# A change to a kernel

A Trainium2 kernel in raw Bass. Each change is traced through the code before it is run; then its result is given, and at the end why.

## The inputs

From the reference program:

~~~python
D_MODEL = 1024
BATCH = 1
SEQ = 1024
DEPTH = 1
CHUNK = 64
EPS = 1e-6
D_MIX = D_MODEL
SB_HEADS = 8
SB_HEAD_DIM = 64
SB_WIDTH = SB_HEADS * SB_HEAD_DIM
SB_QBLOCK = 128
GDN_HEADS = 4
GDN_HEAD_DIM = 128
GDN_WIDTH = GDN_HEADS * GDN_HEAD_DIM
CONV_WIDTH = 4
SB_QKV_COLS = 3 * SB_WIDTH
GDN_QKV_COLS = 3 * GDN_WIDTH
GDN_GATE_COLS = GDN_WIDTH
IN_COLS = SB_QKV_COLS + GDN_QKV_COLS + GDN_GATE_COLS + 2 * GDN_HEADS
PEER_HEADS = 8
N_KEYS = 128
N_EXPERTS = N_KEYS * N_KEYS
PEER_TOPK = 16
PEER_QDIM = 256
PEER_HALF = PEER_QDIM // 2
PEER_TOKEN_BLOCK = 128
kernel_name = "hybrid_sbattn_gdn_peer_layer"
_drawn_inputs = setup_inputs
def setup_inputs(seed: int = 0) -> dict:
    key = jax.random.key(seed)
    ks = jax.random.split(key, 18)
    f32 = jnp.float32
    nrm = lambda k, shape, sc: jax.random.normal(k, shape, f32) * sc
    dt = jnp.exp(jax.random.uniform(ks[8], (DEPTH, GDN_HEADS), f32, np.log(1e-3), np.log(1e-1)))
    return {
        "x": jax.random.normal(ks[0], (BATCH, SEQ, D_MODEL), f32),
        "norm1_w": 1.0 + nrm(ks[1], (DEPTH, D_MODEL), 0.02),
        "w_in": nrm(ks[2], (DEPTH, D_MODEL, IN_COLS), D_MODEL ** -0.5),
        "sb_q_norm_w": 1.0 + nrm(ks[3], (DEPTH, SB_HEAD_DIM), 0.02),
        "sb_k_norm_w": 1.0 + nrm(ks[4], (DEPTH, SB_HEAD_DIM), 0.02),
        "sb_out_norm_w": 1.0 + nrm(ks[5], (DEPTH, SB_WIDTH), 0.02),
        "gdn_conv_w": nrm(ks[6], (DEPTH, CONV_WIDTH, GDN_QKV_COLS), CONV_WIDTH ** -0.5),
        "gdn_a_log": jnp.log(jax.random.uniform(ks[7], (DEPTH, GDN_HEADS), f32, 1.0, 16.0)),
        "gdn_dt_bias": dt + jnp.log(-jnp.expm1(-dt)),
        "gdn_out_norm_w": 1.0 + nrm(ks[9], (DEPTH, GDN_HEAD_DIM), 0.02),
        "w_out": nrm(ks[10], (DEPTH, D_MIX, D_MODEL), D_MIX ** -0.5),
        "norm2_w": 1.0 + nrm(ks[11], (DEPTH, D_MODEL), 0.02),
        "peer_w_q": nrm(ks[12], (DEPTH, D_MODEL, PEER_HEADS * PEER_QDIM), D_MODEL ** -0.5),
        "peer_sub_keys_1": nrm(ks[13], (DEPTH, PEER_HEADS, N_KEYS, PEER_HALF), PEER_HALF ** -0.5),
        "peer_sub_keys_2": nrm(ks[14], (DEPTH, PEER_HEADS, N_KEYS, PEER_HALF), PEER_HALF ** -0.5),
        "peer_u": nrm(ks[15], (DEPTH, N_EXPERTS, D_MODEL), D_MODEL ** -0.5),
        "peer_v": nrm(ks[16], (DEPTH, N_EXPERTS, D_MODEL), PEER_TOPK ** -0.5),
    }
def setup_inputs(seed=0):
    import zlib
    import numpy as np
    out = dict(_drawn_inputs(seed))
    spreads = {}
    factors = {'sb_q_norm_w': 5.4,
     'sb_k_norm_w': 6.286,
     'sb_out_norm_w': 10.346,
     'gdn_out_norm_w': 15.937,
     'norm2_w': 13.164}
    for name, (base, spread) in spreads.items():
        noise = np.random.default_rng([zlib.crc32(name.encode()), seed]).standard_normal(out[name].shape)
        drawn = base * np.exp(spread * noise) if base else spread * noise
        out[name] = __import__('jax').numpy.asarray(drawn.astype(out[name].dtype))
    for name, factor in factors.items():
        out[name] = (out[name] * factor).astype(out[name].dtype)
    return out
~~~

## The kernel

This version passes the check below. Parts that the changes do not touch are left out, as marked.

~~~python
import math
from contextlib import ExitStack
import concourse.bass as bass
from concourse import mybir
F32 = mybir.dt.float32
BF16 = mybir.dt.bfloat16
U32 = mybir.dt.uint32
ALU = mybir.AluOpType
ACT = mybir.ActivationFunctionType
AX = mybir.AxisListType
P = 128
S, D = 1024, 1024
NB = S // P
KC = D // P
SBH, SBD = 8, 64
GH, GD = 4, 128
CHUNK = 64
TAPS = 4
SBW, GW = SBH * SBD, GH * GD
COL_SV = 2 * SBW
COL_G = 3 * SBW
COL_GATE = COL_G + 3 * GW
COL_AB = COL_GATE + GW
INC = COL_AB + 2 * GH
PH, NK, TOPK = 8, 128, 16
SLOTS = PH * TOPK
GS = 4
NG = SLOTS // GS
EPS = 1e-6
HALF = 512
NEG = -1e30
BIG = 3e38
GELU_C = 0.044715
GELU_S = math.sqrt(2.0 / math.pi)
CH = []
for _c in range(8):
    CH.append(("g", _c, COL_G + _c * P))
    CH.append(("s", _c, _c * P))
for _c in range(4):
    CH.append(("v", _c, COL_G + (8 + _c) * P))
NCH = len(CH)
def conv_count(n):
    return sum(k in "gv" for k, _, _ in CH[:n + 1])
def norm_count(n):
    return sum(k in "gs" for k, _, _ in CH[:n + 1])
def needs_tokens(n):
    return CH[n][0] == "v" or (CH[n][0] == "g" and CH[n][1] >= GH)
def token_count(n):
    return sum(needs_tokens(m) for m in range(n + 1))
def hybrid_layer_kernel(nc, x, norm1_w, w_in, sb_q_norm_w, sb_k_norm_w, sb_out_norm_w, gdn_conv_w,
                        gdn_a_log, gdn_dt_bias, gdn_out_norm_w, w_out, norm2_w, peer_w_q,
                        peer_sub_keys_1, peer_sub_keys_2, peer_u, peer_v, out):
    x_blk = x[0].rearrange("(n p) d -> n p d", p=P)
    out_blk = out[0].rearrange("(n p) d -> n p d", p=P)
    u_rows, v_rows = peer_u[0], peer_v[0]
    def scratch(name, shape):
        return nc.dram_tensor(name, shape, F32, kind="Internal").ap()
# ... lines 58 to 66 left out
    d_subT = scratch("d_subT", (P, 2 * PH, NK))
    d_h = scratch("d_h", (NB, P, D))
    ctx = ExitStack()
    with ctx:
        def sb(name, shape, dt=F32):
            return ctx.enter_context(nc.sbuf_tensor(name, shape, dt))
        def sem(name):
            return ctx.enter_context(nc.semaphore(name))
# ... lines 75 to 89 left out
        work = sb("work", [P, 20160])
# ... lines 91 to 103 left out
        zz = ctx.enter_context(nc.psum_tensor("zz", [P, 2 * HALF], F32))
        rr = ctx.enter_context(nc.psum_tensor("rr", [P, 2 * HALF], F32))
        ox = ctx.enter_context(nc.psum_tensor("ox", [P, 2 * HALF], F32))
        va = ctx.enter_context(nc.psum_tensor("va", [P, 2 * HALF], F32))
        def bank(t, n):
            return t[:, n * HALF:(n + 1) * HALF]
        w_in_sb = weights[:, :].rearrange("p (k n) -> p k n", k=KC)
        xT = work[:, 0:KC * S].rearrange("p (k t) -> p k t", k=KC)
        x_all = work[:, 8192:8192 + NB * D].rearrange("p (n d) -> p n d", n=NB)
        sub_in = work[:, 16384:16384 + PH * NK].rearrange("p (h k) -> p h k", h=PH)
        sub_out = work[:, 17408:17408 + PH * NK].rearrange("p (h k) -> p h k", h=PH)
        vec_rows = work[:, 18432:18560]
        A0 = 8192
        def tile_a(n):
            return work[:, A0 + n * 512:A0 + (n + 1) * 512]
        s_ring = [tile_a(n) for n in range(6)]
        e_ring = [tile_a(6 + n) for n in range(2)]
# ... lines 121 to 126 left out
        hist = work[:, A0 + 11280:A0 + 11280 + 36].rearrange("p (c k) -> p c k", c=12)
# ... lines 128 to 130 left out
        stage_x = [work[:, A0 + n * 1024:A0 + (n + 1) * 1024].rearrange("p (k t) -> p k t", k=KC) for n in range(2)]
# ... lines 132 to 145 left out
        y_buf = work[:, 18944:18944 + D]
        def T(n, m=1):
            return work[:, n * 512:(n + m) * 512]
        def heads(ap, h):
            return ap.rearrange("p (h c) -> p h c", h=h)
# ... lines 151 to 154 left out
        W = 8
# ... lines 156 to 187 left out
        ss8, ms8, y8, a8, r8 = (sm[:, 120 + 8 * n:128 + 8 * n] for n in range(5))
# ... lines 189 to 194 left out
        w_in_landed = [sem(f"w_in_landed{k}") for k in range(KC)]
        w_in_scaled = sem("w_in_scaled")
        w_in_scaled_act = sem("w_in_scaled_act")
        x_landed = [sem(f"x_landed{n}") for n in range(2)]
        x_squared, x_meaned, x_seeded, x_scaled = sem("x_squared"), sem("x_meaned"), sem("x_seeded"), sem("x_scaled")
        x_turned, xT_act, xT_dve = sem("x_turned"), sem("xT_act"), sem("xT_dve")
        sub_landed, sub_turned, sub_copied, sub_stored = (sem("sub_landed"), sem("sub_turned"),
                                                          sem("sub_copied"), sem("sub_stored"))
        projected, evacuated, convolved, exp_done = sem("projected"), sem("evacuated"), sem("convolved"), sem("exp_done")
        silu_done, squared, summed, seeded, normed = (sem("silu_done"), sem("squared"), sem("summed"),
                                                      sem("seeded"), sem("normed"))
        turned, turned_copied = sem("turned"), sem("turned_copied")
        o_stored = [sem(f"o_stored{n}") for n in range(4)]
        tok_stored = [sem(f"tok_stored{n}") for n in range(2)]
        x_staged, tok_projected = sem("x_staged"), sem("tok_projected")
        v_copied, gate_exp, gate_done, ab_sum, ab_exp, ab_done = (sem("v_copied"), sem("gate_exp"), sem("gate_done"),
                                                                   sem("ab_sum"), sem("ab_exp"), sem("ab_done"))
# ... lines 212 to 247 left out
        dotted = sem("dotted")
# ... lines 249 to 253 left out
        R_OUT, R_CONV, R_GOUT, R_Q, R_K = 8, 12, 60, 61, 62
# ... lines 255 to 263 left out
        block = ctx.enter_context(nc.Block())
        def known(e):
            e.wait_ge(consts, 1)
        def settled(e, value):
            if not isinstance(value, int):
                value = e.snap(value)
                e.compute_val(value)
            return value
        def steps_before(b):
            return b * (b + 1) // 2
        def py_loop(e, b, body):
            for t in range(1, b + 1):
                body(t)
        def fori_loop(e, b, body):
            with e.Fori(1, b + 1) as t:
                body(t)
        @block.sync
        def _(sp):
            for n in range(2):
                sp.dma_start(x_all[:, 4 * n:4 * n + 4, :],
                             x_blk[4 * n:4 * n + 4].rearrange("n p d -> p n d")).then_inc(x_landed[n], 16)
            sp.wait_ge(vec_clear, 1)
            for dst, src in vec_loads:
                sp.dma_start(dst, src).then_inc(consts_loaded, 16)
            for n, keys in enumerate((peer_sub_keys_1, peer_sub_keys_2)):
                if n:
                    sp.wait_ge(sub_turned, 1)
                sp.dma_start(sub_in, keys[0].rearrange("h k d -> k h d")).then_inc(sub_landed, 16)
                sp.wait_ge(sub_copied, n + 1)
                sp.dma_start(d_subT.rearrange("p (h c) k -> p h c k", c=2)[:, :, n, :], sub_out).then_inc(sub_stored, 16)
                sp.wait_ge(sub_stored, 16 * (n + 1))
            with sp.Fori(0, 2) as half:
                for n in range(NCH + 2):
                    m = n - 2
                    if m >= 0 and needs_tokens(m):
                        t = token_count(m) - 1
                        dst = d_gv if CH[m][0] == "v" else d_gk
# ... lines 301 to 303 left out
                    if n < NCH and CH[n][0] != "v":
                        kind, c, _ = CH[n]
                        dst = {("g", 0): d_gqT, ("g", 1): d_gkT, ("s", 0): d_qT, ("s", 1): d_kT}[kind, c // 4]
                        sp.wait_ge(normed, NCH * half + n + 1)
                        sp.dma_start(dst[bass.ds(half * 4, 4), :, c % 4, :].rearrange("b p t -> p b t"),
                                     o_ring[n % 4].rearrange("p (b t) -> p b t", b=4)).then_inc(o_stored[n % 4], 16)
            with sp.Fori(0, NB // 2) as pr:
                a0 = pr * 2
                for p in range(2):
                    sp.wait_ge(v_copied, a0 + p + 1)
                    sp.dma_start(d_v[a0 + p], v_out[p]).then_inc(a2_stored[p], 16)
                    sp.wait_ge(gate_done, a0 + p + 1)
                    sp.dma_start(d_gate[a0 + p], g_out[p]).then_inc(a2_stored[p], 16)
                    sp.wait_ge(ab_done, a0 + p + 1)
                    sp.dma_start(d_ab[a0 + p], ab_out[p]).then_inc(a2_stored[p], 16)
            for n in range(4):
                sp.wait_ge(o_stored[n], 16 * 8)
            for n in range(2):
                sp.wait_ge(tok_stored[n], 16 * 8)
                sp.wait_ge(a2_stored[n], 16 * 12)
            def key_block(t, j):
                sp.wait_ge(z_done[0], t)
                sp.wait_ge(z_done[1], t)
                sp.dma_start(kTj, d_kT[j].rearrange("p h c -> p (h c)")).then_inc(k_landed, 16)
                sp.wait_ge(pv_done[0], t)
                sp.wait_ge(pv_done[1], t)
                sp.dma_start(vj, d_v[j]).then_inc(vj_landed, 16)
            def mix_loads(b):
                t0 = steps_before(b)
                count = settled(sp, b)
                known(sp)
                sp.wait_ge(mix_done, count)
                sp.wait_ge(sc_done, 4 * b)
                for dst, src in ((ab_in[:, :], d_ab), (gkT, d_gkT), (gqT, d_gqT), (gk, d_gk), (gv, d_gv)):
# ... lines 338 to 343 left out
            def mix_tail(b):
                t1 = steps_before(b + 1)
                sp.wait_ge(z_done[0], t1)
                sp.wait_ge(z_done[1], t1)
                sp.dma_start(x_in, x_blk[b]).then_inc(xb_landed, 16)
                sp.wait_ge(mix_done, b + 1)
                sp.dma_start(T(0, 4), d_subT.rearrange("p h k -> p (h k)")).then_inc(sub_in_b, 16)
                sp.wait_ge(h_done, b + 1)
                sp.dma_start(d_h[b], h_sb).then_inc(h_stored, 16)
            def h_reload(n):
                sp.dma_start(y_buf, d_h[n]).then_inc(h_back, 16)
            def y_store(n):
                sp.wait_ge(y_done, n + 1)
                sp.dma_start(out_blk[n], y_buf).then_inc(y_stored, 16)
            def key_blocks(b, t0, loop):
                loop(sp, b, lambda t: key_block(t0 + t, b - t if isinstance(b, int) else nc.s_assert_within(
                    b - t, 0, NB - 1, skip_runtime_bounds_check_because="t runs from 1 to b")))
            def iteration(i, loop):
                key_blocks(i, steps_before(i), loop)
                mix_tail(i)
                if not isinstance(i, int) or i < NB - 1:
                    mix_loads(i + 1)
            mix_loads(0)
            sp.wait_ge(tok_projected, NB)
            sp.dma_start(w_out_sb, w_out[0].rearrange("(k p) n -> p k n", p=P)).then_inc(wout_landed, 16)
            sp.dma_start(w_q_sb, peer_w_q[0].rearrange("(k p) n -> p k n", p=P)).then_inc(wq_landed, 16)
# ... lines 370 to 391 left out
        def _(pool):
# ... lines 393 to 409 left out
            def select(m, op, base, pattern, cm, fill=0.0):
                return g.affine_select(out=m, in_=m, compare_op=op, fill=fill, base=base, pattern=pattern,
                                       channel_multiplier=cm)
# ... lines 413 to 432 left out
            def gathers(i, do_u, do_v):
# ... lines 434 to 440 left out
                if do_u:
                    if do_v:
                        mv.then_inc(idx_step, 1)
                        count = settled(pool, i - 1)
                        known(pool)
                        pool.wait_ge(idx_step, count)
                    else:
                        known(pool)
# ... lines 449 to 452 left out
                with pool.Fori(0, NG // 2) as pr:
                    g0 = pr * 2
                    for p in range(2):
# ... lines 456 to 462 left out
                        for k in range(GS):
                            if do_u:
                                count = settled(pool, GS * (NG * (i - 1) + gg) + k + 1)
                                known(pool)
                                pool.wait_ge(dotted, count)
                                nc.gpsimd.indirect_dma_start(
                                    u_ring[:, k, :], None, u_rows,
                                    bass.IndirectOffsetOnAxis(stage_u[p][:, k:k + 1], 0)).then_inc(u_landed[k], 16)
                            if do_v:
                                count = settled(pool, GS * (NG * (i - 2) + gg) + k + 1)
                                known(pool)
                                pool.wait_ge(v_used, count)
                                nc.gpsimd.indirect_dma_start(
                                    v_ring[:, k, :], None, v_rows,
                                    bass.IndirectOffsetOnAxis(stage_v[p][:, k:k + 1], 0)).then_inc(v_landed[k], 16)
            gathers(1, True, False)
            with pool.Fori(2, NB) as i:
                gathers(i, True, True)
            gathers(NB, True, True)
            gathers(NB + 1, False, True)
        @block.scalar
        def _(act):
            a = nc.scalar
            for k in range(KC):
                act.dma_start(w_in_sb[:, k, :], w_in[0, k * P:(k + 1) * P, :]).then_inc(w_in_landed[k], 16)
            act.preload_act_table_set("natural_log_exp_and_others")
            for n in range(NB):
                if n % 4 == 0:
                    act.wait_ge(x_landed[n // 4], 16)
                if n:
                    act.drain()
                a.activation(y_buf, x_all[:, n, :], ACT.Square, accum_out=ss8[:, n:n + 1])
            act.drain()
            a.activation(y8[:, 0:1], ss8[:, 0:1], ACT.Copy).then_inc(x_squared, 1)
            act.wait_ge(x_meaned, 1)
            a.activation(y8, ms8, ACT.Ln)
            act.drain()
            a.activation(y8, y8, ACT.Exp, scale=-0.5).then_inc(x_seeded, 1)
            act.wait_ge(consts_loaded, 16 * len(vec_loads))
            a.activation(a_neg[:, :], a_neg[:, :], ACT.Exp).then_inc(vec_consts, 1)
            for n in range(NB):
                act.wait_ge(x_turned, n + 1)
                a.activation(xT[:, 0:4, n * P:(n + 1) * P], heads(bank(zz if n % 2 == 0 else rr, 0), 4),
                             ACT.Copy).then_inc(xT_act, 1)
            for n in range(2):
                act.wait_ge(sub_turned, n + 1)
                if n:
                    act.wait_ge(sub_stored, 16)
                a.activation(sub_out, heads(ox[:, :], PH), ACT.Copy).then_inc(sub_copied, 1)
            act.wait_ge(vecs_ready, 1)
            for k in range(1, KC, 2):
                act.wait_ge(w_in_landed[k], 16)
                a.activation(w_in_sb[:, k, :], w_in_sb[:, k, :], ACT.Copy, scale=n1w[:, k:k + 1]).then_inc(w_in_scaled_act, 1)
            with act.Fori(0, 2) as half:
                for n in range(NCH + 8):
                    if n < NCH:
                        act.wait_ge(projected, NCH * half + n + 1)
                        if CH[n][0] == "s":
                            if n >= 6:
                                act.wait_ge(normed, NCH * half + n - 5)
                            a.activation(s_ring[n % 6], mm_bank[n % 2], ACT.Copy).then_inc(evacuated, 1)
                        else:
                            c = conv_count(n) - 1
                            if c >= 2:
                                act.wait_ge(convolved, 12 * half + c - 1)
                            a.activation(cb[c % 2][:, 3:515], mm_bank[n % 2], ACT.Copy).then_inc(evacuated, 1)
                    m = n - 1
                    if 0 <= m < NCH and CH[m][0] != "s":
# ... lines 531 to 534 left out
                    if 0 <= m < NCH and CH[m][0] != "v":
# ... lines 536 to 540 left out
                        if c >= 2:
                            act.wait_ge(summed, 16 * half + c - 1)
                        a.activation(sq_ring[c % 2], s_ring[m % 6], ACT.Square).then_inc(squared, 1)
                    m = n - 4
                    if 0 <= m < NCH and CH[m][0] != "v":
                        c = norm_count(m) - 1
                        act.wait_ge(summed, 16 * half + c + 1)
                        if c >= 2:
                            act.wait_ge(normed, NCH * half + m - 1)
                        a.activation(y_ring[c % 2], ss_bank[c % 3], ACT.Ln, bias=EPS)
                        act.drain()
                        a.activation(y_ring[c % 2], y_ring[c % 2], ACT.Exp, scale=-0.5).then_inc(seeded, 1)
                    m = n - 7
                    if 0 <= m < NCH and needs_tokens(m):
                        t = token_count(m) - 1
                        act.wait_ge(turned, 8 * half + t + 1)
                        if t >= 2:
                            act.wait_ge(tok_stored[t % 2], 16 * (4 * half + t // 2))
                        a.activation(tok_ring[t % 2], tr_bank[t % 2], ACT.Copy).then_inc(turned_copied, 1)
                all_normed, all_stored = settled(act, NCH * half + NCH), settled(act, 64 * half + 64)
                known(act)
                act.wait_ge(normed, all_normed)
                for n in range(2):
                    act.wait_ge(tok_stored[n], all_stored)
            for n in range(4):
                act.wait_ge(o_stored[n], 16 * 8)
            with act.Fori(0, NB // 2) as pr:
                a0 = pr * 2
                for p in range(2):
                    a.activation(stage_x[p], xT[:, :, bass.ds((a0 + p) * P, P)], ACT.Copy).then_inc(x_staged, 1)
                for p in range(2):
                    act.wait_ge(tok_projected, a0 + p + 1)
                    a.activation(v_out[p], av_bank[p], ACT.Copy).then_inc(v_copied, 1)
                    a.activation(g_exp[p], ag_bank[p], ACT.Exp, scale=-1.0)
                    a.activation(ab_e[p][:, 4:8], ab_bank[p][:, 4:8], ACT.Exp, scale=-1.0).then_inc(gate_exp, 1)
                    act.wait_ge(ab_sum, a0 + p + 1)
                    a.activation(ab_e[p][:, 0:4], ab_e[p][:, 0:4], ACT.Exp)
                    act.drain()
                    a.activation(ab_e[p][:, 0:4], ab_e[p][:, 0:4], ACT.Ln, bias=1.0).then_inc(ab_exp, 1)
                after = settled(act, 24 * a0 + 48)
                known(act)
                for p in range(2):
                    act.wait_ge(a2_stored[p], after)
            def fill(i, g, v):
                if not v:
                    return
                for k in range(GS):
                    n = GS * (NG * (i - 2) + g) + k + 1
                    act.wait_ge(v_used, n)
                    known(act)
                    a.activation(diag[:, k, :], ident[:, :], ACT.Copy,
                                 scale=act_w[:, bass.ds(g * GS + k, 1)]).then_inc(diag_done, 1)
            def seed(y, ms, s):
                a.activation(y, ms, ACT.Ln)
                act.drain()
                a.activation(y, y, ACT.Exp, scale=-0.5).then_inc(s, 1)
            def mixing(b, i, v, loop):
# ... lines 598 to 601 left out
                act.wait_ge(spread_done, b + 1)
                a.activation(t_qd, bank(zz, 0), ACT.Exp).then_inc(qd_exp, 1)
                act.wait_ge(decay_arg, b + 1)
                a.activation(t_dt, t_dt, ACT.Exp).then_inc(decay_exp, 1)
                act.wait_ge(tt_turned, b + 1)
                a.activation(t_T, bank(ox, 1), ACT.Copy).then_inc(tt_copied, 1)
                fill(i, 1, v)
                for lv in range(1, 6):
                    act.wait_ge(p_done, 5 * b + lv)
                    a.activation(t_p, bank(zz, 0), ACT.Copy).then_inc(p_copied, 1)
                    fill(i, 1 + lv, v)
                act.wait_ge(uw_done, b + 1)
                a.activation(t_u, bank(rr, 1), ACT.Copy)
                a.activation(t_wT, bank(ox, 1), ACT.Copy).then_inc(uw_copied, 1)
                fill(i, 7, v)
                fill(i, 8, v)
                act.wait_ge(og_done, b + 1)
                a.activation(mix[:, 512:1024], bank(ox, 0), ACT.Copy).then_inc(og_copied, 1)
                def key_step(t, g):
                    fill(i, g, v)
                    for hg in range(2):
                        act.wait_ge(z_done[hg], t + 1)
                        a.activation(att_l[hg], bank(zz, hg), ACT.Abs)
                        act.drain()
                        a.activation(att_l[hg], att_l[hg], ACT.Exp, scale=-1.0)
                        act.drain()
                        a.activation(att_l[hg], att_l[hg], ACT.Ln, bias=1.0).then_inc(l_done[hg], 1)
                    for hg in range(2):
                        act.wait_ge(arg_done[hg], t + 1)
                        a.activation(att_u[hg], att_u[hg], ACT.Exp).then_inc(w_done[hg], 1)
# ... lines 632 to 659 left out
                for q in range(4):
                    act.wait_ge(sc_done, 4 * b + q + 1)
                    a.activation(sc[:, 2 * q:2 * q + 2, :, :],
                                 bank(zz if q < 2 else rr, q % 2).rearrange("p (h c k) -> p h c k", h=2, c=2),
                                 ACT.Copy).then_inc(sc_copied, 1)
                for q in range(7):
                    fill(i, g + 7 + q, v)
# ... lines 667 to 669 left out
            def ending(i, u):
                if u:
                    act.wait_ge(gelu_arg, i)
                    a.activation(gelu_t[:, :], gelu_t[:, :], ACT.Exp, scale=-2.0 * GELU_S).then_inc(gelu_exp, 1)
            def rest_groups(i, g, v):
                with act.Fori(g, NG) as gg:
                    fill(i, gg, v)
# ... lines 677 to 690 left out
        def _(dve):
            v = nc.vector
            def spread(ap, h, n):
                return ap.unsqueeze(2).to_broadcast([P, h, n])
            def every(ap, h):
                return ap.unsqueeze(1).to_broadcast([P, h, ap.shape[1]])
            def newton(r, y, ms, a):
                v.tensor_tensor(a, y, y, ALU.mult)
                dve.drain()
                v.tensor_tensor(a, a, ms, ALU.mult)
                dve.drain()
                v.scalar_tensor_tensor(r, a, -3.0, y, ALU.add, ALU.mult)
                dve.drain()
            def one_over_one_plus(e):
                v.tensor_scalar(e, e, 1.0, BIG, ALU.add, ALU.min)
                dve.drain()
                v.reciprocal(e, e)
                dve.drain()
            v.memset(vec_rows, 0.0).then_inc(vec_clear, 1)
            dve.wait_ge(x_squared, 1)
            v.memset(hist, 0.0).then_inc(dotted, GS)
            v.tensor_scalar(ms8, ss8, 1.0 / D, EPS, ALU.mult, ALU.add).then_inc(x_meaned, 1)
            dve.wait_ge(x_seeded, 1)
            newton(r8, y8, ms8, a8)
            for n in range(NB):
                v.tensor_scalar(x_all[:, n, :], x_all[:, n, :], r8[:, n:n + 1], -0.5, ALU.mult, ALU.mult).then_inc(x_scaled, 1)
            for n in range(NB):
                dve.wait_ge(x_turned, n + 1)
                v.tensor_copy(xT[:, 4:8, n * P:(n + 1) * P], heads(bank(zz if n % 2 == 0 else rr, 1), 4)).then_inc(xT_dve, 1)
            dve.wait_ge(vec_turned, 1)
            v.tensor_copy(vecs[:, :], bank(va, 1)[:, 0:P])
            dve.drain()
            v.tensor_scalar(vecs[:, R_Q:R_Q + 1], vecs[:, R_Q:R_Q + 1], -0.5 * SBD ** -0.5, None, ALU.mult)
            v.tensor_scalar(vecs[:, R_K:R_K + 1], vecs[:, R_K:R_K + 1], -0.5, None, ALU.mult).then_inc(vecs_ready, 1)
            for k in range(0, KC, 2):
                dve.wait_ge(w_in_landed[k], 16)
                v.tensor_scalar(w_in_sb[:, k, :], w_in_sb[:, k, :], n1w[:, k:k + 1], None, ALU.mult).then_inc(w_in_scaled, 1)
            dve.wait_ge(sub_stored, 32)
            with dve.Fori(0, 2) as half:
                for n in range(NCH + 8):
                    if n < NCH and CH[n][0] != "s":
                        c = conv_count(n) - 1
                        w = [R_CONV + 12 * k + CH[n][1] + (8 if CH[n][0] == "v" else 0) for k in range(TAPS)]
                        dve.wait_ge(evacuated, NCH * half + n + 1)
                        v.tensor_copy(cb[c % 2][:, 0:3], hist[:, c, :])
                        dve.drain()
# ... lines 737 to 750 left out
                    if 0 <= m < NCH:
# ... lines 752 to 759 left out
                            v.scalar_tensor_tensor(t1, ss_bank[c % 3], EPS, t0, ALU.add, ALU.mult)
                            dve.drain()
                            v.scalar_tensor_tensor(t0, t1, -3.0, y, ALU.add, ALU.mult)
                            scale = (vecs[:, R_Q + ck // 4:R_Q + ck // 4 + 1] if kind == "s"
                                     else -0.5 * (GD ** -0.5 if ck < GH else 1.0))
                        dve.drain()
                        if m >= 4:
                            dve.wait_ge(o_stored[m % 4], 16 * (4 * half + m // 4))
                        if m >= 4 and needs_tokens(m - 4):
                            dve.wait_ge(turned, 8 * half + token_count(m - 4))
                        if kind != "v":
                            v.scalar_tensor_tensor(o_ring[m % 4], s_ring[m % 6], scale, t0, ALU.mult, ALU.mult).then_inc(normed, 1)
                        else:
                            v.tensor_copy(o_ring[m % 4], s_ring[m % 6]).then_inc(normed, 1)
                all_stored, all_turned = settled(dve, 64 * half + 64), settled(dve, 8 * half + 8)
                known(dve)
                for n in range(4):
                    dve.wait_ge(o_stored[n], all_stored)
                dve.wait_ge(turned, all_turned)
            dve.wait_ge(vec_consts, 1)
            dve.wait_ge(turned_copied, 16)
            with dve.Fori(0, NB // 2) as pr:
                a0 = pr * 2
                for p in range(2):
                    dve.wait_ge(gate_exp, a0 + p + 1)
                    v.tensor_tensor(ab_y[p], ab_bank[p][:, 0:4], dt_b[:, :], ALU.add)
                    dve.drain()
                    v.scalar_tensor_tensor(ab_e[p][:, 0:4], ab_y[p], -1.0, ab_y[p], ALU.mult, ALU.min).then_inc(ab_sum, 1)
                    one_over_one_plus(g_exp[p])
                    v.tensor_tensor(g_out[p], ag_bank[p], g_exp[p], ALU.mult).then_inc(gate_done, 1)
                    dve.wait_ge(ab_exp, a0 + p + 1)
                    v.scalar_tensor_tensor(ab_out[p][:, 0:4], ab_y[p], 0.0, ab_e[p][:, 0:4], ALU.max, ALU.add)
                    one_over_one_plus(ab_e[p][:, 4:8])
                    v.tensor_copy(ab_out[p][:, 4:8], ab_e[p][:, 4:8])
                    v.scalar_tensor_tensor(ab_out[p][:, 0:4], ab_out[p][:, 0:4], -1.0, a_neg[:, :], ALU.mult, ALU.mult).then_inc(ab_done, 1)
                after = settled(dve, 24 * a0 + 48)
                known(dve)
                for p in range(2):
                    dve.wait_ge(a2_stored[p], after)
            v.memset(g_sel, 0.0)
            dve.drain()
            def fill(i, g, u, slots=range(GS)):
                if not u:
                    return
                for k in slots:
                    dve.wait_ge(u_landed[k], 16 * (NG * (i - 1) + g + 1))
                    v.scalar_tensor_tensor(u_ring[:, k, :], u_ring[:, k, :], 1.0, hn_cur, ALU.mult, ALU.mult,
                                           accum_out=dots[:, bass.ds(g * GS + k, 1)]).then_inc(dotted, 1)
            def mixing(b, i, u, loop):
                t0 = steps_before(b)
# ... lines 810 to 1010 left out
            def ending(i, m, u, w):
# ... lines 1012 to 1032 left out
                if w:
                    dve.wait_ge(h_back, 16 * (i - 1))
                    dve.wait_ge(v_used, GS + SLOTS * (i - 1))
                    v.tensor_tensor(y_buf, va[:, :], y_buf, ALU.add).then_inc(y_done, 1)
            def rest_groups(i, g, u):
                with dve.Fori(g, NG) as gg:
                    fill(i, gg, u)
# ... lines 1040 to 1052 left out
        def _(pe):
            t_ = nc.tensor
            def mm(out_, lhsT, rhs, start=True, stop=True):
                return t_.matmul(out_, lhsT, rhs, start=start, stop=stop, skip_group_check=True)
            def turn(dst, src, n):
                for c in range(n):
                    last = t_.transpose(dst[:, c * P:(c + 1) * P], src[:, c * P:(c + 1) * P], ident[:, :])
                return last
            pe.wait_ge(consts, 1)
            t_.nop().then_inc(v_used, GS)
            for n in range(NB):
                pe.wait_ge(x_scaled, n + 1)
                if n >= 2:
                    pe.wait_ge(xT_act, n - 1)
                    pe.wait_ge(xT_dve, n - 1)
                turn((zz if n % 2 == 0 else rr)[:, :], x_all[:, n, :], KC).then_inc(x_turned, 1)
            pe.wait_ge(consts_loaded, 16 * len(vec_loads))
            turn(bank(va, 1), vec_rows, 1).then_inc(vec_turned, 1)
            for n in range(2):
                pe.wait_ge(sub_landed, 16 * (n + 1))
                if n:
                    pe.wait_ge(sub_copied, 1)
                turn(ox[:, :], work[:, 16384:17408], PH).then_inc(sub_turned, 1)
            pe.wait_ge(w_in_scaled, KC // 2)
            pe.wait_ge(w_in_scaled_act, KC // 2)
            pe.wait_ge(xT_act, NB)
            pe.wait_ge(xT_dve, NB)
            pe.wait_ge(sub_copied, 2)
            with pe.Fori(0, 2) as half:
                for n in range(NCH + 8):
                    if n < NCH:
                        col = CH[n][2]
                        if n >= 2:
                            pe.wait_ge(evacuated, NCH * half + n - 1)
                        for k in range(KC):
                            last = mm(mm_bank[n % 2], w_in_sb[:, k, col:col + P], xT[:, k, bass.ds(half * HALF, HALF)],
# ... lines 1089 to 1091 left out
                    if 0 <= m < NCH and CH[m][0] != "v":
                        c = norm_count(m) - 1
                        if c >= 3:
                            pe.wait_ge(normed, NCH * half + m - 2)
                        pe.wait_ge(squared, 16 * half + c + 1)
                        mm(ss_bank[c % 3], (ones if CH[m][0] == "g" else mean64)[:, :], sq_ring[c % 2]).then_inc(summed, 1)
                    m = n - 6
                    if 0 <= m < NCH and needs_tokens(m):
                        t = token_count(m) - 1
                        pe.wait_ge(normed, NCH * half + m + 1)
                        if t >= 2:
                            pe.wait_ge(turned_copied, 8 * half + t - 1)
                        turn(tr_bank[t % 2], o_ring[m % 4], 4).then_inc(turned, 1)
                all_normed, all_turned = settled(pe, NCH * half + NCH), settled(pe, 8 * half + 8)
                known(pe)
                pe.wait_ge(normed, all_normed)
                pe.wait_ge(turned_copied, all_turned)
            with pe.Fori(0, NB // 2) as pr:
                a0 = pr * 2
                for p in range(2):
                    pe.wait_ge(x_staged, a0 + p + 1)
                    for bk, c0, n in ((av_bank[p], COL_SV, SBW), (ag_bank[p], COL_GATE, GW), (ab_bank[p], COL_AB, 2 * GH)):
                        for k in range(KC):
                            last = mm(bk, stage_x[p][:, k, :], w_in_sb[:, k, c0:c0 + n], k == 0, k == KC - 1)
                    last.then_inc(tok_projected, 1)
                after = settled(pe, a0 + 2)
                known(pe)
                pe.wait_ge(v_copied, after)
                pe.wait_ge(gate_done, after)
                pe.wait_ge(ab_done, after)
            def fill(i, g, v, first=False, slots=range(GS)):
                if not v:
                    return
                for k in slots:
                    pe.wait_ge(v_landed[k], 16 * (NG * (i - 2) + g + 1))
                    pe.wait_ge(diag_done, GS * (NG * (i - 2) + g) + k + 1)
                    st = first and k == 0
                    mm(bank(va, 0), diag[:, k, :], v_ring[:, k, 0:512], st)
                    mm(bank(va, 1), diag[:, k, :], v_ring[:, k, 512:1024], st).then_inc(v_used, 1)
            def four(dst, lhs, rhs):
                for h in range(GH):
                    last = mm(heads(dst, 4)[:, h, :], heads(lhs, 4)[:, h, :], heads(rhs, 4)[:, h, :])
                return last
            def mixing(b, i, v, loop):
                t0 = steps_before(b)
                pe.wait_ge(g_split, b + 1)
                mm(bank(ox, 1)[:, 0:4], upto[:, :], ab_in[:, 0:4])
                mm(bank(ox, 1)[:, 4:12], ones[:, :], g_sel).then_inc(g_summed, 1)
                fill(i, 0, v, first=True)
                pe.wait_ge(diags_ready, b + 1)
                mm(bank(zz, 0), ones[:, :], t_xt)
                mm(bank(zz, 1), ones[:, :], t_p).then_inc(spread_done, 1)
                four(bank(rr, 0), gkT, gkT)
                four(bank(rr, 1), gkT, gqT).then_inc(pairs_done, 1)
                pe.wait_ge(tt_first, b + 1)
                turn(bank(ox, 1), t_TT, 4).then_inc(tt_turned, 1)
                fill(i, 1, v)
                for lv in range(1, 6):
# ... lines 1150 to 1152 left out
                    else:
                        pe.wait_ge(t_ready, 5 * b + lv - 1)
                    four(bank(zz, 0), t_xt, t_T).then_inc(p_done, 1)
                    pe.wait_ge(p_copied, 5 * b + lv)
                    if lv < 5:
# ... lines 1158 to 1161 left out
                four(bank(rr, 1), t_TT, t_vb)
                four(bank(ox, 1), t_kbg, t_TT).then_inc(uw_done, 1)
                og = bank(ox, 0)
                pe.wait_ge(uw_copied, b + 1)
# ... lines 1166 to 1252 left out
            def rest_groups(i, g):
                if isinstance(g, int) and g == 0:
                    fill(i, 0, True, first=True)
                    g = 1
                with pe.Fori(g, NG) as gg:
                    fill(i, gg, True)
                count = settled(pe, i - 1)
                known(pe)
                pe.wait_ge(y_done, count)
# ... lines 1262 to 1267 left out
_INS = ["x", "norm1_w", "w_in", "sb_q_norm_w", "sb_k_norm_w", "sb_out_norm_w", "gdn_conv_w", "gdn_a_log",
        "gdn_dt_bias", "gdn_out_norm_w", "w_out", "norm2_w", "peer_w_q", "peer_sub_keys_1", "peer_sub_keys_2",
        "peer_u", "peer_v"]
def kernel(**inputs):
# ... lines 1272 to 1276 left out
    for name in _INS:
        a = np.ascontiguousarray(inputs[name])
        arrays[f"in_{name}"] = a
        args.append(nc.dram_tensor(f"in_{name}", a.shape, mybir.dt.from_np(a.dtype), kind="ExternalInput").ap())
    out = nc.dram_tensor("out_y", (1, S, D), F32, kind="ExternalOutput").ap()
# ... lines 1282 to 1285 left out
~~~

## The check

Each version is built for the chip and then run in the instruction-level simulator with its race detector on. The run must end, and the outputs must be finite and agree with the reference within bounds. A version can fail by a data race, a semaphore race, a deadlock, NaN or inf, wrong values, a read of memory that it has not written, or a refusal by the build. The simulator fills memory that was never written with NaN and refuses most reads of bytes that still belong to an earlier tile.

## Change 1, to the kernel above

~~~diff
--- before.py
+++ after.py
@@ -32,13 +32,13 @@
 BIG = 3e38
 GELU_C = 0.044715
 GELU_S = math.sqrt(2.0 / math.pi)
+_COLS = {"g": COL_G, "v": COL_G + 8 * P, "s": 0}
 CH = []
-for _c in range(8):
-    CH.append(("g", _c, COL_G + _c * P))
-    CH.append(("s", _c, _c * P))
-for _c in range(4):
-    CH.append(("v", _c, COL_G + (8 + _c) * P))
+for _kind in "gsvgs" * 3 + "gvgss":
+    _c = sum(k == _kind for k, _, _ in CH)
+    CH.append((_kind, _c, _COLS[_kind] + _c * P))
 NCH = len(CH)
+ACT_CHUNKS = (1, 4, 7)
 def conv_count(n):
     return sum(k in "gv" for k, _, _ in CH[:n + 1])
 def norm_count(n):
@@ -110,8 +110,9 @@
         w_in_sb = weights[:, :].rearrange("p (k n) -> p k n", k=KC)
         xT = work[:, 0:KC * S].rearrange("p (k t) -> p k t", k=KC)
         x_all = work[:, 8192:8192 + NB * D].rearrange("p (n d) -> p n d", n=NB)
-        sub_in = work[:, 16384:16384 + PH * NK].rearrange("p (h k) -> p h k", h=PH)
-        sub_out = work[:, 17408:17408 + PH * NK].rearrange("p (h k) -> p h k", h=PH)
+        sub_at = [work[:, n:n + PH * NK] for n in (16384, 18560, 17408)]
+        sub_in = sub_at[0:2]
+        sub_out = [sub_at[2], sub_at[0]]
         vec_rows = work[:, 18432:18560]
         A0 = 8192
         def tile_a(n):
@@ -198,7 +199,7 @@
         x_landed = [sem(f"x_landed{n}") for n in range(2)]
         x_squared, x_meaned, x_seeded, x_scaled = sem("x_squared"), sem("x_meaned"), sem("x_seeded"), sem("x_scaled")
         x_turned, xT_act, xT_dve = sem("x_turned"), sem("xT_act"), sem("xT_dve")
-        sub_landed, sub_turned, sub_copied, sub_stored = (sem("sub_landed"), sem("sub_turned"),
+        sub_landed, sub_turned, sub_copied, sub_stored = ([sem("sub_landed0"), sem("sub_landed1")], sem("sub_turned"),
                                                           sem("sub_copied"), sem("sub_stored"))
         projected, evacuated, convolved, exp_done = sem("projected"), sem("evacuated"), sem("convolved"), sem("exp_done")
         silu_done, squared, summed, seeded, normed = (sem("silu_done"), sem("squared"), sem("summed"),
@@ -286,12 +287,11 @@
             for dst, src in vec_loads:
                 sp.dma_start(dst, src).then_inc(consts_loaded, 16)
             for n, keys in enumerate((peer_sub_keys_1, peer_sub_keys_2)):
-                if n:
-                    sp.wait_ge(sub_turned, 1)
-                sp.dma_start(sub_in, keys[0].rearrange("h k d -> k h d")).then_inc(sub_landed, 16)
+                sp.dma_start(heads(sub_in[n], PH), keys[0].rearrange("h k d -> k h d")).then_inc(sub_landed[n], 16)
+            for n in range(2):
                 sp.wait_ge(sub_copied, n + 1)
-                sp.dma_start(d_subT.rearrange("p (h c) k -> p h c k", c=2)[:, :, n, :], sub_out).then_inc(sub_stored, 16)
-                sp.wait_ge(sub_stored, 16 * (n + 1))
+                sp.dma_start(d_subT.rearrange("p (h c) k -> p h c k", c=2)[:, :, n, :],
+                             heads(sub_out[n], PH)).then_inc(sub_stored, 16)
             with sp.Fori(0, 2) as half:
                 for n in range(NCH + 2):
                     m = n - 2
@@ -310,11 +310,11 @@
             with sp.Fori(0, NB // 2) as pr:
                 a0 = pr * 2
                 for p in range(2):
-                    sp.wait_ge(v_copied, a0 + p + 1)
+                    sp.wait_ge(v_copied, a0 + p + 3)
                     sp.dma_start(d_v[a0 + p], v_out[p]).then_inc(a2_stored[p], 16)
-                    sp.wait_ge(gate_done, a0 + p + 1)
+                    sp.wait_ge(gate_done, a0 + p + 3)
                     sp.dma_start(d_gate[a0 + p], g_out[p]).then_inc(a2_stored[p], 16)
-                    sp.wait_ge(ab_done, a0 + p + 1)
+                    sp.wait_ge(ab_done, a0 + p + 3)
                     sp.dma_start(d_ab[a0 + p], ab_out[p]).then_inc(a2_stored[p], 16)
             for n in range(4):
                 sp.wait_ge(o_stored[n], 16 * 8)
@@ -485,13 +485,14 @@
             a = nc.scalar
             for k in range(KC):
                 act.dma_start(w_in_sb[:, k, :], w_in[0, k * P:(k + 1) * P, :]).then_inc(w_in_landed[k], 16)
+            a.nop().then_inc(v_copied, 2)
             act.preload_act_table_set("natural_log_exp_and_others")
             for n in range(NB):
                 if n % 4 == 0:
                     act.wait_ge(x_landed[n // 4], 16)
                 if n:
                     act.drain()
-                a.activation(y_buf, x_all[:, n, :], ACT.Square, accum_out=ss8[:, n:n + 1])
+                a.activation(work[:, 0:D], x_all[:, n, :], ACT.Square, accum_out=ss8[:, n:n + 1])
             act.drain()
             a.activation(y8[:, 0:1], ss8[:, 0:1], ACT.Copy).then_inc(x_squared, 1)
             act.wait_ge(x_meaned, 1)
@@ -506,11 +507,9 @@
                              ACT.Copy).then_inc(xT_act, 1)
             for n in range(2):
                 act.wait_ge(sub_turned, n + 1)
-                if n:
-                    act.wait_ge(sub_stored, 16)
-                a.activation(sub_out, heads(ox[:, :], PH), ACT.Copy).then_inc(sub_copied, 1)
+                a.activation(sub_out[n], (ox, zz)[n][:, :], ACT.Copy).then_inc(sub_copied, 1)
             act.wait_ge(vecs_ready, 1)
-            for k in range(1, KC, 2):
+            for k in ACT_CHUNKS:
                 act.wait_ge(w_in_landed[k], 16)
                 a.activation(w_in_sb[:, k, :], w_in_sb[:, k, :], ACT.Copy, scale=n1w[:, k:k + 1]).then_inc(w_in_scaled_act, 1)
             with act.Fori(0, 2) as half:
@@ -564,12 +563,15 @@
                     act.wait_ge(tok_stored[n], all_stored)
             for n in range(4):
                 act.wait_ge(o_stored[n], 16 * 8)
-            with act.Fori(0, NB // 2) as pr:
-                a0 = pr * 2
+            for p in range(2):
+                a.activation(stage_x[p], xT[:, :, p * P:(p + 1) * P], ACT.Copy).then_inc(x_staged, 1)
+            def pair(a0, more):
                 for p in range(2):
-                    a.activation(stage_x[p], xT[:, :, bass.ds((a0 + p) * P, P)], ACT.Copy).then_inc(x_staged, 1)
-                for p in range(2):
-                    act.wait_ge(tok_projected, a0 + p + 1)
+                    count = settled(act, a0 + p + 1)
+                    known(act)
+                    act.wait_ge(tok_projected, count)
+                    if more:
+                        a.activation(stage_x[p], xT[:, :, bass.ds((a0 + 2 + p) * P, P)], ACT.Copy).then_inc(x_staged, 1)
                     a.activation(v_out[p], av_bank[p], ACT.Copy).then_inc(v_copied, 1)
                     a.activation(g_exp[p], ag_bank[p], ACT.Exp, scale=-1.0)
                     a.activation(ab_e[p][:, 4:8], ab_bank[p][:, 4:8], ACT.Exp, scale=-1.0).then_inc(gate_exp, 1)
@@ -581,6 +583,9 @@
                 known(act)
                 for p in range(2):
                     act.wait_ge(a2_stored[p], after)
+            with act.Fori(0, NB // 2 - 1) as pr:
+                pair(pr * 2, True)
+            pair(NB - 2, False)
             def fill(i, g, v):
                 if not v:
                     return
@@ -707,6 +712,8 @@
                 v.reciprocal(e, e)
                 dve.drain()
             v.memset(vec_rows, 0.0).then_inc(vec_clear, 1)
+            v.nop().then_inc(gate_done, 2)
+            v.nop().then_inc(ab_done, 2)
             dve.wait_ge(x_squared, 1)
             v.memset(hist, 0.0).then_inc(dotted, GS)
             v.tensor_scalar(ms8, ss8, 1.0 / D, EPS, ALU.mult, ALU.add).then_inc(x_meaned, 1)
@@ -722,7 +729,7 @@
             dve.drain()
             v.tensor_scalar(vecs[:, R_Q:R_Q + 1], vecs[:, R_Q:R_Q + 1], -0.5 * SBD ** -0.5, None, ALU.mult)
             v.tensor_scalar(vecs[:, R_K:R_K + 1], vecs[:, R_K:R_K + 1], -0.5, None, ALU.mult).then_inc(vecs_ready, 1)
-            for k in range(0, KC, 2):
+            for k in [k for k in range(KC) if k not in ACT_CHUNKS]:
                 dve.wait_ge(w_in_landed[k], 16)
                 v.tensor_scalar(w_in_sb[:, k, :], w_in_sb[:, k, :], n1w[:, k:k + 1], None, ALU.mult).then_inc(w_in_scaled, 1)
             dve.wait_ge(sub_stored, 32)
@@ -1069,12 +1076,13 @@
             pe.wait_ge(consts_loaded, 16 * len(vec_loads))
             turn(bank(va, 1), vec_rows, 1).then_inc(vec_turned, 1)
             for n in range(2):
-                pe.wait_ge(sub_landed, 16 * (n + 1))
+                pe.wait_ge(sub_landed[n], 16)
                 if n:
-                    pe.wait_ge(sub_copied, 1)
-                turn(ox[:, :], work[:, 16384:17408], PH).then_inc(sub_turned, 1)
-            pe.wait_ge(w_in_scaled, KC // 2)
-            pe.wait_ge(w_in_scaled_act, KC // 2)
+                    pe.wait_ge(xT_act, NB)
+                    pe.wait_ge(xT_dve, NB)
+                turn((ox, zz)[n][:, :], sub_in[n], PH).then_inc(sub_turned, 1)
+            pe.wait_ge(w_in_scaled, KC - len(ACT_CHUNKS))
+            pe.wait_ge(w_in_scaled_act, len(ACT_CHUNKS))
             pe.wait_ge(xT_act, NB)
             pe.wait_ge(xT_dve, NB)
             pe.wait_ge(sub_copied, 2)
@@ -1109,16 +1117,14 @@
             with pe.Fori(0, NB // 2) as pr:
                 a0 = pr * 2
                 for p in range(2):
+                    pe.wait_ge(v_copied, a0 + p + 1)
+                    pe.wait_ge(gate_done, a0 + p + 1)
+                    pe.wait_ge(ab_done, a0 + p + 1)
                     pe.wait_ge(x_staged, a0 + p + 1)
                     for bk, c0, n in ((av_bank[p], COL_SV, SBW), (ag_bank[p], COL_GATE, GW), (ab_bank[p], COL_AB, 2 * GH)):
                         for k in range(KC):
                             last = mm(bk, stage_x[p][:, k, :], w_in_sb[:, k, c0:c0 + n], k == 0, k == KC - 1)
                     last.then_inc(tok_projected, 1)
-                after = settled(pe, a0 + 2)
-                known(pe)
-                pe.wait_ge(v_copied, after)
-                pe.wait_ge(gate_done, after)
-                pe.wait_ge(ab_done, after)
             def fill(i, g, v, first=False, slots=range(GS)):
                 if not v:
                     return
~~~

### Trace

1. The hunks in diff order.
- CH becomes "gsvgs"*3 + "gvgss". ACT_CHUNKS = (1, 4, 7) is new.
- sub_in and sub_out become lists over work columns 16384, 18560 and 17408.
- sub_landed becomes two semaphores.
- The SP key loads lose their sub_turned wait, and the SP stores lose their sub_stored waits.
- The SP waits on v_copied, gate_done and ab_done rise by 2.
- ScalarE gets a nop adding 2 to v_copied, and its Square output moves from y_buf to work[:, 0:D].
- The ScalarE sub copy takes ox then zz, without its sub_stored wait.
- The w_in scaling is split 3 to 5 between ScalarE and VectorE.
- The stage_x copies are issued one pair ahead.
- VectorE gets two nops adding 2 to gate_done and ab_done.
- The PE key turns use ox and zz, and the PE waits move to the front of each token step.

2. The new CH by hand: 0 g0, 1 s0, 2 v0, 3 g1, 4 s1, 5 g2, 6 s2, 7 v1, 8 g3, 9 s3, 10 g4, 11 s4, 12 v2, 13 g5, 14 s5, 15 g6, 16 v3, 17 g7, 18 s6, 19 s7. That is 8 g, 8 s and 4 v, so NCH is 20. The columns are COL_G + c*128, COL_G + (8+c)*128 and c*128, as before. Tokens fall at 2, 7, 10, 12, 13, 15, 16 and 17, which is 8, matching `8 * half`.

3. Do the norm rings still hold? y_ring[c % 2] is reused after `normed >= NCH*half + m - 1`, meaning channel m-2 is done. Norm channel c-2 now sits at m-2 or earlier, so the wait covers it. ss_bank[c % 3] waits for channel m-3, and c-3 sits there or earlier. sq_ring is counted in c. These three close on their printed waits.

4. Does o_ring still hold? SP stores slot n%4 only under `CH[n][0] != "v"`. VectorE waits for every m >= 4: `dve.wait_ge(o_stored[m % 4], 16 * (4 * half + m // 4))`. For half 0:
- m=4 wants o_stored[0] >= 16. Channel 0 is g, so this is met.
- m=5 wants o_stored[1] >= 16. Channel 1 is s, so this is met.
- m=6 wants o_stored[2] >= 16. Channel 2 is v and is not stored there. The first store on slot 2 is n=6, which waits `normed >= 7`, the very increment VectorE would issue after this wait.

This is a cycle. In the old order the v channels stood at 16 to 19, so each slot had four stores by then. Slot 0 now gets only n=0, 4 and 8 per half, 48 in all, against 64 at m=16 and `all_stored` = 64. The few left-out SP lines at 301 belong to the token branch. Even an increment there could not be assumed, since the printed old counts fit non-v stores alone. A hang in the channel loop follows.

5. What is met before that loop? The key buffers come first. sub_at[1] is columns 18560 to 19584. x_all ends at 16384, sub_at[0] is 16384 to 17408, sub_at[2] is 17408 to 18432, and vec_rows is 18432 to 18560. Those are disjoint. y_buf starts at 18944, but the Square no longer writes there. hist starts at A0 + 11280 = 8192 + 11280 = 19472 and ends at 19508, which lies inside sub_at[1].

6. Who orders hist against the key load? VectorE does `dve.wait_ge(x_squared, 1)` then `v.memset(hist, 0.0)`. SP does `sp.wait_ge(vec_clear, 1)`, issues the vector loads, then both key DMAs back to back. vec_clear precedes the memset, and SP waits for nothing issued after it. VectorE has not waited for sub_landed[1] before the memset. x_squared depends on x_landed only, and by the Trainium skill's DMA page (Bandwidth & Descriptors) being on the same queue is not a substitute for waiting on the completion semaphore. So the DMA write of columns 19472 to 19508 and the memset write of the same bytes are unordered.

In the old code the only key input ended at 17408, and the Square into y_buf, which does overlap hist, was ordered by x_squared. If the memset lands last, 36 key values per partition become zero. If the DMA lands last, hist holds keys at the first convolution. Either way this is a write-write race in the preamble.

7. Are the other key accesses sound? PE turns sub_in[1] into zz after xT_act and xT_dve reach 8, so both engines have finished reading zz. ScalarE overwrites sub_at[0] after sub_turned 2, and matmul-class instructions complete in order, so turn 0 has finished reading it. sub_stored 32 gates VectorE before its channel loop. These close.

8. Square into work[:, 0:D]: later xT writes by ScalarE to k=0 follow its drain. VectorE writes only k=4 to 7, columns 4096 and up. The scratch is clear of them.

9. w_in scaling: VectorE takes 0, 2, 3, 5 and 6, five chunks, and ScalarE takes 1, 4 and 7, three chunks. PE waits for 5 and 3. The chunks are disjoint and complete.

10. Token pairs:
- PE at a0=0, p=0 waits v_copied >= 1, and the nop gave 2. At p=1 it waits >= 2.
- At a0=2, p=0 it wants 3, meaning block 0 is evacuated.
- gate_done and ab_done count the same way.
- x_staged: two ahead, then two per trip for 3 trips, gives 8. PE's last wait is 8.
- stage_x[p] is rewritten after tok_projected a0+p+1, so its reader is done.
- The SP waits +3 match the seeded 2.
- The last pair has NB-2 = 6, more=False.

The nops are sequencer-only, but they carry initial credits rather than completion, so no data rests on them.

11. Weighing. Two faults stand. The cycle at m=6 is certain but lies in the channel loop, after all the key work. The unordered overlap of hist and the second key buffer sits in the preamble and holds for every schedule as an absence of order, so a detector based on ordering should stop there first. The forecast is a data race on work columns 19472 to 19508. The hang on o_stored[2] is what would show if that race went unreported.

Verdict before the run: it fails with a data race (chance of passing: 2 in 100).

### Result

The version failed with a data race.

~~~text
RaceCondition: Single-core race (core 0)
WRITE(work) without proper synchronization with prior op WRITE(work) that updates sub_landed1 to 16, but this WRITE only waited on sub_landed1 >= 0. The prior op is SDMA packets on HWDGE queue of SP (qSPDynamicHW) engines 0,1,2,3,4,5,6,7,8,9,10,11,12,13,14,15 (#14 on engine 0).
Prior Instruction I-67 :  SP DMACopy out=[dt.float32@work_set+18560:[[20160, 128], [128, 8], [1, 128]]] in=[dt.float32@in_peer_sub_keys_2_set:[[128, 128], [16384, 8], [1, 128]]] queue=qSPDynamicHW mode=Copy oob_is_err=True cce_op=AluOpType.bypass single_packet=False ant_dge_precooked=True  update:S[sub_landed1]+=16
Current Instruction I-3099 : DVE Memset out=[dt.float32@work_set+19472:[[20160, 128], [1, 36]]] mode=Const constant=0  update:S[dotted]+=4
~~~

## Trying a fix

Step 6 found this: I-67 is the key load into sub_at[1] at 18560, counted by sub_landed1, and I-3099 is the hist memset at 19472 that adds 4 to dotted. The memset must follow sub_stored 32. Step 4's o_stored cycle is hidden behind it and is mended too.

~~~diff
--- before.py
+++ after.py
@@ -307,5 +307,6 @@
                         sp.wait_ge(normed, NCH * half + n + 1)
                         sp.dma_start(dst[bass.ds(half * 4, 4), :, c % 4, :].rearrange("b p t -> p b t"),
-                                     o_ring[n % 4].rearrange("p (b t) -> p b t", b=4)).then_inc(o_stored[n % 4], 16)
+                                     o_ring[n % 4].rearrange("p (b t) -> p b t", b=4)).then_inc(
+                                         o_stored[(norm_count(n) - 1) % 4], 16)
             with sp.Fori(0, NB // 2) as pr:
                 a0 = pr * 2
@@ -716,5 +717,4 @@
             v.nop().then_inc(ab_done, 2)
             dve.wait_ge(x_squared, 1)
-            v.memset(hist, 0.0).then_inc(dotted, GS)
             v.tensor_scalar(ms8, ss8, 1.0 / D, EPS, ALU.mult, ALU.add).then_inc(x_meaned, 1)
             dve.wait_ge(x_seeded, 1)
@@ -734,4 +734,6 @@
                 v.tensor_scalar(w_in_sb[:, k, :], w_in_sb[:, k, :], n1w[:, k:k + 1], None, ALU.mult).then_inc(w_in_scaled, 1)
             dve.wait_ge(sub_stored, 32)
+            v.memset(hist, 0.0).then_inc(dotted, GS)
+            dve.drain()
             with dve.Fori(0, 2) as half:
                 for n in range(NCH + 8):
@@ -771,6 +773,7 @@
                                      else -0.5 * (GD ** -0.5 if ck < GH else 1.0))
                         dve.drain()
-                        if m >= 4:
-                            dve.wait_ge(o_stored[m % 4], 16 * (4 * half + m // 4))
+                        if m >= 4 and CH[m - 4][0] != "v":
+                            prior = norm_count(m - 4) - 1
+                            dve.wait_ge(o_stored[prior % 4], 16 * (4 * half + prior // 4 + 1))
                         if m >= 4 and needs_tokens(m - 4):
                             dve.wait_ge(turned, 8 * half + token_count(m - 4))
~~~

sub_stored 32 follows both key turns, so the memset no longer meets the load, and the drain precedes the first hist read. Counting stores by norm index gives each semaphore 4 per half, so the totals of 64 and 128 stand. The store of channel m is awaited at m + 4, before its semaphore is used again. The left-out token stores and the later dotted increment remain risks; likely both hold, since gathers come after the channel loop. Chance of passing: 82 in 100.

The patched version passed the check.

The run showed no race and no hang; it was not run on a chip. The patch cures both faults and gives up only the early place of the memset. "The memset must follow sub_stored 32" is too strong: `sub_turned` 2 already covers load and read. "The store of channel m is awaited at m + 4" fails for 17 to 19, which `all_stored` covers. No run tested the `o_stored` hunks alone.

## Why change 1 failed

Two writes of the same bytes by a DMA and by an engine that did not issue it need a semaphore path between them. The rule comes from the message, and the Trainium skill's DMA page adds that data is known to have landed only from the full completion count. Before the change, no key buffer reached `hist`: key input ended at column 17408.

A chip would be exposed too (not run): a memset between the landing and PE's read zeroes 36 key values per partition, and a later landing leaves keys as convolution history.

The trace in hindsight. The forecast before the run was right, and steps 5 and 6 decided it.

The second fault, step 4, recounts as stated, but the run stopped at the race, so the hang was never seen. The patched version does not have it: at m = 6 VectorE waits for no store, since channel 2 is v, and the semaphores count by norm index, so the end waits of 64 and 128 hold. Step 4 touches the left-out token lines but rests on the printed counts.

To carry over. When a staging buffer is added inside a shared scratch tensor, list every view of those columns, early initialising memsets included, and find what orders each pair of accesses of the same bytes of which at least one is a write; between a DMA and an engine that did not issue it that is a semaphore path. When a channel order changes, recount per-slot store semaphores whose waits assumed the old order.
